# Projection stage reworked: Q and gMLP-V projected with 512-wide weights, the projection blocks reordered, and the RoPE and normalisation helper generalised

A Trainium2 kernel in Tile, reviewed for correctness before it was run.

## The reference

~~~python
import math
import jax, jax.numpy as jnp
from jax import lax
import numpy as np
D_MODEL = 1024
BATCH = 1
SEQ = 2048
DEPTH = 2
GRID_W = 64
CHUNK = 128
Q_BLOCK = 128
D_A = D_MODEL // 2
H_A = 8
HD_A = D_A // H_A
D_B = D_MODEL // 2
HEAD_DIM = 64
H_B = D_B // HEAD_DIM
KV_HEADS = 2
Q_PER_KV = H_B // KV_HEADS
D_KV = KV_HEADS * HEAD_DIM
ROPE_AXIS_DIM = HEAD_DIM // 2
ROPE_THETA = 10000.0
EPS = 1e-6
SPLITS = (D_A, D_A, D_A, D_B, D_KV, D_KV, D_B)
D_IN = sum(SPLITS)
D_MIX = D_A + D_B
kernel_name = "hybrid_gmlp_axial_gqa_encoder"
def rmsnorm(x, g):
    xf = x.astype(jnp.float32)
    y = xf * lax.rsqrt(jnp.mean(xf * xf, axis=-1, keepdims=True) + EPS)
    return (y * g.astype(jnp.float32)).astype(x.dtype)
def layernorm(x, g, b):
    xf = x.astype(jnp.float32)
    mu = jnp.mean(xf, axis=-1, keepdims=True)
    var = jnp.mean(jnp.square(xf - mu), axis=-1, keepdims=True)
    y = (xf - mu) * lax.rsqrt(var + EPS)
    return (y * g.astype(jnp.float32) + b.astype(jnp.float32)).astype(x.dtype)
def axial_rope_tables(seq_len):
    rows = seq_len // GRID_W
    row = jnp.broadcast_to(jnp.arange(rows, dtype=jnp.float32)[:, None], (rows, GRID_W)).reshape(-1)
    col = jnp.broadcast_to(jnp.arange(GRID_W, dtype=jnp.float32)[None, :], (rows, GRID_W)).reshape(-1)
    inv = ROPE_THETA ** (-jnp.arange(0, ROPE_AXIS_DIM, 2, dtype=jnp.float32) / ROPE_AXIS_DIM)
    ang_r = row[:, None] * inv[None, :]
    ang_c = col[:, None] * inv[None, :]
    return jnp.cos(ang_r), jnp.sin(ang_r), jnp.cos(ang_c), jnp.sin(ang_c)
def _rot_half(x, cos, sin):
    n = x.shape[-1] // 2
    c = cos[:, None, :].astype(x.dtype)
    s = sin[:, None, :].astype(x.dtype)
    x1, x2 = x[..., :n], x[..., n:]
    return jnp.concatenate([x1 * c - x2 * s, x2 * c + x1 * s], axis=-1)
def apply_axial_rope(x, tables):
    cr, sr, cc, sc = tables
    xr = _rot_half(x[..., :ROPE_AXIS_DIM], cr, sr)
    xc = _rot_half(x[..., ROPE_AXIS_DIM:], cc, sc)
    return jnp.concatenate([xr, xc], axis=-1)
def gmlp_group(u, v, ln_g, ln_b, ws, sb):
    b, s, _ = v.shape
    nc = s // CHUNK
    vn = layernorm(v, ln_g, ln_b).reshape(b, nc, CHUNK, H_A, HD_A)
    z = jnp.einsum('hij,bcjhd->bcihd', ws, vn) + sb.T[None, None, :, :, None]
    return u * z.reshape(b, s, D_A)
def gqa_axial_attention(q, k, v, qn_g, kn_g, tables):
    b, s, _ = q.shape
    q = rmsnorm(q.reshape(b, s, H_B, HEAD_DIM), qn_g)
    k = rmsnorm(k.reshape(b, s, KV_HEADS, HEAD_DIM), kn_g)
    v = v.reshape(b, s, KV_HEADS, HEAD_DIM)
    q = apply_axial_rope(q, tables)
    k = apply_axial_rope(k, tables)
    scale = HEAD_DIM ** -0.5
    nb = s // Q_BLOCK
    qb = q.reshape(b, nb, Q_BLOCK, KV_HEADS, Q_PER_KV, HEAD_DIM).transpose(1, 0, 2, 3, 4, 5)
    def attend(qblk):
        sc = jnp.einsum('bqkgd,bskd->bkgqs', qblk, k).astype(jnp.float32) * scale
        p = jax.nn.softmax(sc, axis=-1).astype(v.dtype)
        return jnp.einsum('bkgqs,bskd->bqkgd', p, v)
    o = lax.map(attend, qb)
    return o.transpose(1, 0, 2, 3, 4, 5).reshape(b, s, D_B)
def setup_inputs(seed: int = 0) -> dict:
    key = jax.random.key(seed)
    ks = jax.random.split(key, 12)
    f32 = jnp.float32
    x = jax.random.normal(ks[0], (BATCH, SEQ, D_MODEL), f32)
    w_in = jax.random.normal(ks[1], (DEPTH, D_MODEL, D_IN), f32) * D_MODEL ** -0.5
    w_out = jax.random.normal(ks[2], (DEPTH, D_MIX, D_MODEL), f32) * D_MIX ** -0.5
    pre_g = 1.0 + 0.05 * jax.random.normal(ks[3], (DEPTH, D_MODEL), f32)
    post_g = 1.0 + 0.05 * jax.random.normal(ks[4], (DEPTH, D_MODEL), f32)
    ln_a_g = 1.0 + 0.05 * jax.random.normal(ks[5], (DEPTH, D_A), f32)
    ln_a_b = 0.02 * jax.random.normal(ks[6], (DEPTH, D_A), f32)
    spatial_w = jax.random.normal(ks[7], (DEPTH, H_A, CHUNK, CHUNK), f32) * CHUNK ** -0.5
    spatial_b = 1.0 + 0.05 * jax.random.normal(ks[8], (DEPTH, H_A, CHUNK), f32)
    q_norm_g = 1.0 + 0.05 * jax.random.normal(ks[9], (DEPTH, HEAD_DIM), f32)
    k_norm_g = 1.0 + 0.05 * jax.random.normal(ks[10], (DEPTH, HEAD_DIM), f32)
    return {"x": x, "w_in": w_in, "w_out": w_out, "pre_g": pre_g, "post_g": post_g,
            "ln_a_g": ln_a_g, "ln_a_b": ln_a_b, "spatial_w": spatial_w, "spatial_b": spatial_b,
            "q_norm_g": q_norm_g, "k_norm_g": k_norm_g}
def reference(x, w_in, w_out, pre_g, post_g, ln_a_g, ln_a_b, spatial_w, spatial_b, q_norm_g, k_norm_g):
    seq_len = x.shape[1]
    tables = axial_rope_tables(seq_len)
    idx = list(np.cumsum(SPLITS)[:-1])
    for l in range(DEPTH):
        h = rmsnorm(x, pre_g[l])
        proj = jnp.einsum('bsd,de->bse', h, w_in[l])
        u_a, v_a, g_a, q, k, v, g_b = jnp.split(proj, idx, axis=-1)
        y_a = gmlp_group(u_a, v_a, ln_a_g[l], ln_a_b[l], spatial_w[l], spatial_b[l]) * jax.nn.silu(g_a)
        y_b = gqa_axial_attention(q, k, v, q_norm_g[l], k_norm_g[l], tables) * jax.nn.silu(g_b)
        y = jnp.concatenate([y_a, y_b], axis=-1)
        out = jnp.einsum('bse,ed->bsd', y, w_out[l])
        x = x + rmsnorm(out, post_g[l])
    return x
_drawn_inputs = setup_inputs
def setup_inputs(seed=0):
    import zlib
    import numpy as np
    out = dict(_drawn_inputs(seed))
    spreads = {}
    factors = {'ln_a_b': 3.579, 'q_norm_g': 8.0, 'k_norm_g': 8.0}
    for name, (base, spread) in spreads.items():
        noise = np.random.default_rng([zlib.crc32(name.encode()), seed]).standard_normal(out[name].shape)
        drawn = base * np.exp(spread * noise) if base else spread * noise
        out[name] = __import__('jax').numpy.asarray(drawn.astype(out[name].dtype))
    for name, factor in factors.items():
        out[name] = (out[name] * factor).astype(out[name].dtype)
    return out
~~~

## The kernel before

This version passed the check below.

Parts that the change does not touch are left out, as marked.

~~~python
from contextlib import ExitStack
import concourse.bass as bass
import concourse.tile as tile
from concourse import bass_utils, mybir
from concourse.bass import ds, ts
from concourse.masks import make_identity
from concourse._compat import with_exitstack
F32 = mybir.dt.float32
F32R = mybir.dt.float32r
F16 = mybir.dt.float16
I32 = mybir.dt.int32
AF = mybir.ActivationFunctionType
ALU = mybir.AluOpType
AX = mybir.AxisListType
PSUM = bass.MemoryType.PSUM
DRAM = bass.MemoryType.DRAM
P = 128
D = 1024
ND = D // P
GRP = 512
TPG = GRP // P
NH = 8
HD = 64
NKV = 2
EPS = 1e-6
WB = 256
C_U, C_VA, C_GA, C_Q, C_K, C_GB = 0, 512, 1024, 1536, 2048, 2304
RSQRT_MAGIC = float(0x5F3759DF)
EXP_SHIFT = 4.1588830833596715
EXP_BITS = 0x7F800000
V_TOP = float(268 << 23)
NORM_SCALE = -8192.0 / D ** 0.5
@with_exitstack
def encoder(ctx: ExitStack, tc, x, w_in, w_out, pre_g, post_g, ln_a_g, ln_a_b,
            spatial_w, spatial_b, q_norm_g, k_norm_g, rope, out):
    nc = tc.nc
    S = x.shape[1]
    DEPTH = w_in.shape[0]
    NT = S // P
    NG = S // GRP
    HN = 2
    HALF = min(2, NG)
    const = ctx.enter_context(tc.tile_pool(name="const", bufs=1))
    big = ctx.enter_context(tc.tile_pool(name="big", bufs=6))
    wp = ctx.enter_context(tc.tile_pool(name="wp", bufs=7))
    fp = ctx.enter_context(tc.tile_pool(name="fp", bufs=12))
    rowp = ctx.enter_context(tc.tile_pool(name="rowp", bufs=5))
    lay = ctx.enter_context(tc.tile_pool(name="lay", bufs=1))
    small = ctx.enter_context(tc.tile_pool(name="small", bufs=2))
    psum = ctx.enter_context(tc.tile_pool(name="psum", bufs=1, space=PSUM))
    dram = ctx.enter_context(tc.tile_pool(name="dram", bufs=1, space=DRAM))
    def big_t(shape, name, dt=F32R):
        return big.tile(shape, dt, name=name, tag="big")
    def w_t(shape, name, dt=F32R):
        return wp.tile(shape, dt, name=name, tag="w")
    def f_t(name, n=GRP, dt=F32):
        return fp.tile([P, n], dt, name=name, tag="f")
    def row_t(name, shape=(P, D), dt=F32):
        return rowp.tile(list(shape), dt, name=name, tag="row")
    def ps_t(name):
        return psum.tile([P, GRP], F32, name=name, tag="ps", bufs=7)
# ... lines 62 to 69 left out
    PE, ACT, DVE, POOL = Pinned(nc.tensor), Pinned(nc.scalar), Pinned(nc.vector), Pinned(nc.gpsimd)
    ident = const.tile([P, P], F32, name="ident")
    make_identity(nc, ident)
    ones1 = const.tile([1, P], F32, name="ones1")
    nc.vector.memset(ones1, 1.0)
    two = const.tile([P, 32], F32, name="two")
# ... lines 76 to 79 left out
    one_h = const.tile([P, 32], F16, name="one_h")
    nc.vector.memset(one_h, 1.0)
    ws_d = dram.tile([P, 2, NH * P], F32, name="ws_d")
    xn_d = [[dram.tile([P, D], F32, name=f"xn_{l}_{t}") for t in range(NT)] for l in range(DEPTH - 1)]
    q_d = [dram.tile([NH, 2, HD, GRP], F16, name=f"q_d{g}") for g in range(NG)]
    m_d = [dram.tile([NH, 2, GRP], F16, name=f"m_d{g}") for g in range(NG)]
    gb_d = [dram.tile([P, TPG, NH * HD], F32, name=f"gb_d{g}") for g in range(NG)]
    y_d = [dram.tile([P, ND, 2, GRP], F32, name=f"y_d{g}") for g in range(NG)]
    h_d = [dram.tile([P, D], F32, name=f"h_d{t}") for t in range(HN * TPG)]
    a_d = [dram.tile([P, D], F32, name=f"a_d{j}") for j in range(TPG)]
    z_d = [dram.tile([P, 4, GRP], F32, name=f"z_d{g}") for g in range(NG)]
    def x_src(l, t):
        return x[0, t * P:(t + 1) * P, :] if l == 0 else xn_d[l - 1][t]
    def x_dst(l, t):
        return out[0, t * P:(t + 1) * P, :] if l == DEPTH - 1 else xn_d[l][t]
    def rsqrt_steps(ms, n, tag, v):
        y = small.tile([P, n], F32, name="rs_y", tag=f"rs_y{tag}")
        t = small.tile([P, n], F32, name="rs_t", tag=f"rs_t{tag}")
        steps = [lambda: v.tensor_scalar(y.bitcast(I32), ms.bitcast(I32), -0.5, RSQRT_MAGIC, ALU.mult, ALU.add)]
        for _ in range(3):
            steps += [lambda: v.tensor_tensor(t, y, y, ALU.mult),
                      lambda: v.scalar_tensor_tensor(t, t, -0.5, ms, ALU.mult, ALU.mult),
                      lambda: v.scalar_tensor_tensor(y, t, 1.5, y, ALU.add, ALU.mult)]
        return y, steps
    def rsqrt_row_steps(ss, z, tag, v):
        m = small.tile([P, 1], F32, name="rs_m", tag=f"rs_m{tag}")
        t = small.tile([P, 1], F32, name="rs_t", tag=f"rs_t{tag}")
# ... lines 107 to 111 left out
        return steps
    def rsqrt(ms, n, tag):
        y, steps = rsqrt_steps(ms, n, tag, nc.vector)
        for f in steps:
            f()
# ... lines 117 to 119 left out
    class Background:
# ... lines 121 to 123 left out
        def add(self, delay, f):
            self.jobs.append((self.now + delay, f))
            self.jobs.sort(key=lambda j: j[0])
        def tick(self):
            self.now += 1
            for _ in range(2):
                if self.jobs and self.jobs[0][0] <= self.now:
                    self.jobs.pop(0)[1]()
        def flush(self):
            while self.jobs:
                self.jobs.pop(0)[1]()
    sums = psum.tile([P, GRP], F32, name="sums")
    bg = Background()
    PASSES = ((0, 0), (0, 1), (1, 0))
    class Project:
# ... lines 139 to 142 left out
        def norm_row(self):
            self.g_row = lay.tile([P, D], F32, name="g_row")
            nc.sync.dma_start(self.g_row, pre_g[self.l].partition_broadcast(P))
            nc.scalar.mul(self.g_row, self.g_row, 1.0 / NORM_SCALE)
        def begin(self):
            self.w_kv = self.split_w(self.load_w([C_K]), 2)
        def gains(self):
            l = self.l
            self.two = lay.tile([P, 32], F32, name="two_v")
            self.gain_q = lay.tile([P, 2, HD], F32, name="gain_q")
            self.gain_k = lay.tile([P, 2, HD], F32, name="gain_k")
            for gain, src in ((self.gain_k, k_norm_g), (self.gain_q, q_norm_g)):
                nc.sync.dma_start(gain[:, 0, :], src[l].partition_broadcast(P))
                gv = gain[:, 1, :].rearrange("p (a h i) -> p a h i", a=2, h=2)
                sv = src[l].rearrange("(a h i) -> a h i", a=2, h=2)
                for h in range(2):
                    nc.sync.dma_start(gv[:, :, h, :], sv[:, 1 - h, :].partition_broadcast(P))
            top = small.tile([P, 2], F32, name="g_top")
            e = small.tile([P, 1], F32, name="g_exp")
            inv = small.tile([P, 1], F32, name="g_inv")
# ... lines 163 to 169 left out
            nc.vector.tensor_scalar(self.gain_k, self.gain_k, inv, None, ALU.mult)
            nc.vector.tensor_scalar(self.gain_q, self.gain_q, e, HD ** -0.5, ALU.mult, ALU.mult)
        def spatial_weights(self):
            l = self.l
            self.lng = lay.tile([P, 4], F32, name="lng")
            nc.sync.dma_start(self.lng, ln_a_g[l].rearrange("(t p) -> p t", p=P))
            self.zbias = lay.tile([P, 4, P], F32, name="zbias")
            wsT = row_t("wsT")
            for hf in range(2):
                raw = f_t("fa")
                nc.sync.dma_start(raw.rearrange("p (g j) -> p g j", g=4),
                                  spatial_w[l, 4 * hf:4 * hf + 4].rearrange("g i j -> i g j"))
                hi = f_t("fh", dt=F32R)
                lo = f_t("fl", dt=F32R)
                def t(hf=hf, raw=raw, hi=hi, lo=lo):
                    ps = ps_t("pt")
                    for g in range(4):
                        PE.transpose(ps[:, g * P:(g + 1) * P], raw[:, g * P:(g + 1) * P], ident)
                    sl = slice(hf * GRP, (hf + 1) * GRP)
                    nc.vector.tensor_copy(wsT[:, sl], ps)
                    nc.scalar.copy(hi, wsT[:, sl])
                    nc.gpsimd.tensor_tensor(lo, wsT[:, sl], hi.bitcast(F32), ALU.subtract)
                    nc.sync.dma_start(ws_d[:, 0, sl], hi.bitcast(F32))
                    nc.sync.dma_start(ws_d[:, 1, sl], lo.bitcast(F32))
                bg.add(WS_DELAY + 2 * hf, t)
            lnb = f_t("fb")
            nc.sync.dma_start(lnb, ln_a_b[l].partition_broadcast(P))
            sb = row_t("sb_row", (1, D))
            nc.sync.dma_start(sb, spatial_b[l:l + 1].rearrange("o g i -> o (g i)"))
            for c in range(4):
                def b(c=c):
                    ps = ps_t("pt")
                    PE.matmul(ps[:, 0:2 * P], lnb[:, c * P:(c + 1) * P], wsT[:, 2 * c * P:(2 * c + 2) * P],
                              start=True, stop=False)
                    PE.matmul(ps[:, 0:2 * P], ones1, sb[:, 2 * c * P:(2 * c + 2) * P], start=False, stop=True)
                    nc.vector.tensor_copy(self.zbias[0:HD, c, :], ps[0:HD, 0:P])
                    nc.vector.tensor_copy(self.zbias[HD:P, c, :], ps[HD:P, P:2 * P])
                bg.add(WS_DELAY + 8 + 2 * c, b)
        def load_w(self, cols):
            raw = w_t([P, ND, WB], "w_raw", F32)
            n = WB // len(cols)
            for i, c in enumerate(cols):
                nc.sync.dma_start(raw[:, :, i * n:(i + 1) * n],
                                  w_in[self.l, :, c:c + n].rearrange("(d p) e -> p d e", p=P))
            return raw
        def split_w(self, raw, n=4):
            hi = w_t([P, ND, WB], "w_hi")
            lo = w_t([P, ND, WB], "w_lo")
            for d in range(0, ND, n):
                sl = slice(d, d + n)
                nc.scalar.copy(hi[:, sl], raw[:, sl])
                nc.vector.tensor_tensor(lo[:, sl], raw[:, sl], hi.bitcast(F32)[:, sl], ALU.subtract)
            return hi, lo
        def hT_jobs(self, g, tail=False):
            hT = [big_t([P, 2, ND // 2, GRP], "hT") for _ in range(2)]
            xs = [None] * TPG
            act, dve = (ACT, DVE) if tail else (nc.scalar, nc.vector)
            def prep(j):
                def f():
                    done = self.l > 0 and g < HN
                    src = h_d[g * TPG + j] if done else x_src(self.l, g * TPG + j)
                    if done:
                        xs[j] = xt = [f_t("x_h") for _ in range(2)]
                        for i in range(2):
                            nc.sync.dma_start(xt[i], src[:, i * GRP:(i + 1) * GRP])
                        return
                    row = row_t("x_t")
                    xs[j] = xt = [row[:, 0:GRP], row[:, GRP:D]]
                    nc.sync.dma_start(row, src)
                    if self.g_row is None:
                        self.norm_row()
                    junk = ps_t("sq")
                    parts = small.tile([P, 2], F32, name="ss_x", bufs=4)
                    for i in range(2):
                        nc.scalar.activation(junk, xt[i], AF.Square, accum_out=parts[:, i:i + 1])
                    z = small.tile([P, 1], F32, name="rs_x", bufs=4)
                    for f in rsqrt_row_steps(parts, z, "x", nc.vector):
                        f()
                    for i in range(2):
                        nc.vector.scalar_tensor_tensor(xt[i], xt[i], z, self.g_row[:, i * GRP:(i + 1) * GRP],
                                                       ALU.mult, ALU.mult)
                return f
            def trans(j, q):
                def f():
                    ps = ps_t("pt").rearrange("p (d t) -> p d t", d=4)
                    for d in range(4):
                        PE.transpose(ps[:, d, :], xs[j][q][:, d * P:(d + 1) * P], ident)
                    sl = slice(j * P, (j + 1) * P)
                    act.copy(hT[q][:, 0, :, sl], ps)
                    dve.tensor_tensor(hT[q][:, 1, :, sl], ps, hT[q].bitcast(F32)[:, 0, :, sl], ALU.subtract)
                return f
            return hT, [prep(j) for j in range(TPG)], [trans(j, q) for j in range(TPG) for q in range(2)]
        def proj_tok(self, hT, j, w, ps=None, c0=0):
            if ps is None:
                ps = ps_t("pp")
            n = 0
            for a, b in PASSES:
                for d in range(ND):
                    PE.matmul(ps[:, c0:c0 + WB], hT[d // 4][:, a, d % 4, j * P:(j + 1) * P], w[b][:, d, :],
                              start=(n == 0), stop=(n == 3 * ND - 1))
                    n += 1
                bg.tick()
            return ps
        def proj_ch(self, hT, w, c0):
            ps = ps_t("pp")
            n = 0
            for a, b in PASSES:
                for d in range(ND):
                    PE.matmul(ps, w[b][:, d, c0:c0 + P], hT[d // 4][:, a, d % 4, :],
                              start=(n == 0), stop=(n == 3 * ND - 1))
                    n += 1
                    if n % 4 == 0:
                        bg.tick()
            return ps
        def rope_rows(self, g, gain):
            cs = f_t("fa").rearrange("p (t a d) -> p t a d", t=TPG, a=2)
            nc.sync.dma_start(cs.rearrange("p t a d -> p t (a d)"),
                              rope[g * GRP:(g + 1) * GRP, :].rearrange("(t p) e -> p t e", p=P))
            nc.gpsimd.tensor_tensor(cs, cs, gain.unsqueeze(1).broadcast_to([P, TPG, 2, HD]), ALU.mult)
            return cs
        def norm_rope(self, banks, n, tb):
            ms = small.tile([P, len(banks), 2, n], F32, name="ms_q", tag=f"ms_q{n}")
            for i, src in enumerate(banks):
                sq = f_t("fb").rearrange("p (t h d) -> p t h d", t=2, d=HD)[:, :, 0:n]
                nc.scalar.activation(sq, src, AF.Square)
                nc.vector.tensor_reduce(ms[:, i], sq, AX.X, ALU.add)
            msf = ms.rearrange("p b t h -> p (b t h)")
            nc.vector.tensor_scalar(msf, msf, 1.0 / HD, EPS, ALU.mult, ALU.add)
            rs = rsqrt(msf, len(banks) * 2 * n, f"q{n}").rearrange("p (b t h) -> p b t h", t=2, h=n)
            outs = []
            for i, src in enumerate(banks):
                qn, t1, t2 = [f_t("fc").rearrange("p (t h d) -> p t h d", t=2, d=HD)[:, :, 0:n] for _ in range(3)]
                nc.vector.tensor_tensor(qn, src, rs[:, i].unsqueeze(3).broadcast_to([P, 2, n, HD]), ALU.mult)
                tbi = tb[:, 2 * i:2 * i + 2]
                nc.gpsimd.tensor_tensor(t1, qn, tbi[:, :, 0:1, :].broadcast_to([P, 2, n, HD]), ALU.mult)
                for c in range(0, HD, 32):
                    for lo, hi in ((c, c + 16), (c + 16, c)):
                        nc.vector.tensor_tensor(t2[:, :, :, lo:lo + 16], qn[:, :, :, hi:hi + 16],
                                                tbi[:, :, 1:2, lo:lo + 16].broadcast_to([P, 2, n, 16]), ALU.mult)
                nc.vector.tensor_tensor(qn, t1, t2, ALU.add)
                outs.append(qn)
            return outs
        def banked(self, hT, w):
            banks = []
            for i in range(TPG // 2):
                ps = self.proj_tok(hT, 2 * i, w)
                banks.append(self.proj_tok(hT, 2 * i + 1, w, ps, WB))
            return banks
        def do_kv(self, g, banks):
            k_st, k_lo, v32, _ = self.kv
            b4 = [ps.rearrange("p (t h d) -> p t h d", t=2, d=HD) for ps in banks]
            for i, ps in enumerate(b4):
                t = g * TPG + 2 * i
                nc.scalar.copy(v32[:, t:t + 2], ps[:, :, 2:4])
            krs = self.norm_rope([ps[:, :, 0:2] for ps in b4], NKV, self.rope_rows(g, self.gain_k))
            for i, kr in enumerate(krs):
                kk = f_t("kk").rearrange("p (n a d) -> p n a d", a=2, d=HD)
                for j in range(2):
                    nc.scalar.copy(kk[:, NKV * j:NKV * (j + 1)], kr[:, j].unsqueeze(2).broadcast_to([P, NKV, 2, HD]))
                    def trans(t=g * TPG + 2 * i + j, j=j, kk=kk):
                        pk = ps_t("pt")
                        for k in range(NKV):
                            PE.transpose(pk[:, k * P:(k + 1) * P], kk[:, NKV * j + k], ident)
                        pk = pk[:, 0:NKV * P].rearrange("p (k s) -> p k s", k=NKV)
                        tt = slice(t * P, (t + 1) * P)
                        nc.scalar.copy(k_st[:, :, tt], pk)
                        nc.vector.tensor_tensor(k_lo[0:HD, :, tt], pk[0:HD], k_st[0:HD, :, tt], ALU.subtract)
                    bg.add(KK_DELAY + 2 * (2 * i + j), trans)
        def do_q(self, g, banks, b):
            qrs = self.norm_rope([ps.rearrange("p (t h d) -> p t h d", t=2, d=HD) for ps in banks], 4,
                                 self.rope_rows(g, self.gain_q))
            for i, qr in enumerate(qrs):
                def trans(i=i, qr=qr):
                    ps = ps_t("pt").rearrange("p (k t) -> p k t", k=2)
                    for t in range(2):
                        for k in range(2):
                            PE.transpose(ps[:, k, t * P:(t + 1) * P], qr[:, t, 2 * k:2 * k + 2, :], ident)
                    hi = f_t("fh", dt=F16).rearrange("p (k t) -> p k t", k=2)
                    lo = f_t("fl", dt=F16).rearrange("p (k t) -> p k t", k=2)
                    nc.scalar.copy(hi, ps)
                    nc.vector.tensor_tensor(lo, ps, hi, ALU.subtract)
                    for a, part in enumerate((hi, lo)):
                        for h in range(2):
                            dst = q_d[g][4 * b + h:4 * b + 4:2, a, :, i * 2 * P:(i + 1) * 2 * P]
                            nc.sync.dma_start(dst.rearrange("k d t -> d k t"),
                                              part[h * HD:(h + 1) * HD])
                bg.add(Q_DELAY + 2 * i, trans)
        def do_va(self, g, vs, ws):
            mv = small.tile([P, TPG, 2], F32, name="mv_v")
            ms = small.tile([P, TPG], F32, name="ms_v")
            for j, v in enumerate(vs):
                st = small.tile([P, 6], F32, name="st_v")
                nc.vector.bn_stats(st, v)
                nc.vector.bn_aggr(mv[:, j], st)
            nc.vector.tensor_scalar_add(ms, mv[:, :, 1], EPS)
            rs = rsqrt(ms, TPG, "v")
            for j, vh in enumerate(vs):
                nc.vector.tensor_scalar(vh, vh, mv[:, j, 0:1], rs[:, j:j + 1], ALU.subtract, ALU.mult)
                s = Obj()
                def split(s=s, vh=vh):
                    s.hi = f_t("fh", dt=F32R)
                    s.lo = f_t("fl", dt=F32R)
                    nc.scalar.copy(s.hi, vh)
                    nc.gpsimd.tensor_tensor(s.lo, vh, s.hi.bitcast(F32), ALU.subtract)
                def mix(c, s=s, j=j):
                    if c == 0:
                        s.zt = f_t("fb").rearrange("p (c i) -> p c i", c=4)
                    pz = ps_t("pt")
                    cs, gs = slice(c * P, (c + 1) * P), slice(2 * c * P, (2 * c + 2) * P)
                    PE.matmul(pz[:, 0:WB], s.hi[:, cs], ws[0][:, gs], start=True, stop=False)
                    PE.matmul(pz[:, 0:WB], s.hi[:, cs], ws[1][:, gs], start=False, stop=False)
                    PE.matmul(pz[:, 0:WB], s.lo[:, cs], ws[0][:, gs], start=False, stop=True)
                    for h in range(2):
                        r = slice(h * HD, (h + 1) * HD)
# ... lines 384 to 386 left out
                    if c == 3:
                        nc.sync.dma_start(z_d[g][:, :, j * P:(j + 1) * P], s.zt)
                bg.add(1 + 5 * j, split)
                for c in range(4):
                    bg.add(VA_DELAY + 5 * j + c, lambda c=c, mix=mix: mix(c))
        def do_gate(self, g, c, pg, pu):
            z = f_t("fb")
            nc.sync.dma_start(z, z_d[g][:, c, :])
            th = f_t("fa")
            nc.scalar.activation(th, pg, AF.Tanh, scale=0.5)
            nc.vector.scalar_tensor_tensor(th, th, 1.0, pg, ALU.add, ALU.mult)
            nc.vector.tensor_tensor(th, pu, th, ALU.mult)
            nc.vector.scalar_tensor_tensor(th, th, 0.5, z, ALU.mult, ALU.mult)
            hi = f_t("fh", dt=F32R)
            lo = f_t("fl", dt=F32R)
            nc.scalar.copy(hi, th)
            nc.gpsimd.tensor_tensor(lo, th, hi.bitcast(F32), ALU.subtract)
            nc.sync.dma_start(y_d[g][:, c, 0], hi.bitcast(F32))
            nc.sync.dma_start(y_d[g][:, c, 1], lo.bitcast(F32))
        def do_gb(self, g, banks, b):
            for i, ps in enumerate(banks):
                th = f_t("fa")
                nc.scalar.activation(th, ps, AF.Tanh, scale=0.5)
                nc.vector.scalar_tensor_tensor(th, th, 1.0, ps, ALU.add, ALU.mult)
                nc.sync.dma_start(gb_d[g][:, 2 * i:2 * i + 2, b * WB:(b + 1) * WB],
                                  th.rearrange("p (t e) -> p t e", t=2))
        def scale_v(self):
            v32, v16 = self.kv[2:]
            top = small.tile([P, 2], F32, name="v_top")
            row = small.tile([1, 1], F32, name="v_row")
            e = small.tile([P, 1], F32, name="v_exp")
# ... lines 418 to 420 left out
            def spread():
                ps = ps_t("pt")
                PE.transpose(ps[0:1, 0:P], top[:, 0:1], ident)
                nc.vector.tensor_reduce(row, ps[0:1, 0:P], AX.X, ALU.max)
            def spread_row():
                self.top = ps_t("pt")
                PE.matmul(self.top[:, 0:1], ones1, row, start=True, stop=True)
            def scale():
                nc.vector.tensor_copy(e, self.top[:, 0:1])
# ... lines 430 to 434 left out
            def apply(i):
                def f():
                    t = slice(4 * i, 4 * i + 4)
                    hi = v16[:, t, :, 0:HD]
                    nc.scalar.activation(hi, v32[:, t], AF.Copy, scale=e)
                    nc.vector.scalar_tensor_tensor(v16[:, t, :, HD:2 * HD], v32[:, t], e, hi, ALU.mult, ALU.subtract)
                return f
            bg.add(6, spread)
            bg.add(11, spread_row)
            bg.add(13, scale)
            for i in range(NT // 4):
                bg.add(14 + i, apply(i))
        def run(self, kv, first, last_jobs, first_wo):
            self.kv = kv
            hTs = {0: first}
            halves = [list(range(h, min(h + HALF, NG))) for h in range(0, NG, HALF)]
            w_kv = self.w_kv
            for n, gs in enumerate(halves):
                if len(gs) > 1:
                    hTs[gs[1]], preps, trans = self.hT_jobs(gs[1])
                    late = self.l == 0 and n == 0
                    for j, f in enumerate(preps):
                        if late:
                            bg.add(8 + j, f)
                        else:
                            f()
                    for m, f in enumerate(trans):
                        bg.add((13 if late else T_DELAY) + 3 * m // 2, f)
                if n == 0:
                    self.gains()
                w = self.split_w(self.load_w([C_Q]))
                for i, g in enumerate(gs):
                    if i == 0:
                        for f in self.stores:
                            f()
                        self.stores = []
                    if i == len(gs) - 1:
                        raw = self.load_w([C_Q + WB])
                    self.do_kv(g, self.banked(hTs[g], w_kv))
                    if i == len(gs) - 1:
                        w_next = self.split_w(raw)
                        raw = self.load_w([C_VA])
                    self.do_q(g, self.banked(hTs[g], w), 0)
                if n == 0:
                    self.spatial_weights()
                w = w_next
                for i, g in enumerate(gs):
                    self.do_q(g, self.banked(hTs[g], w), 1)
                    if i == 0:
                        w_next = self.split_w(raw)
                w = w_next
                raw = self.load_w([C_VA + WB])
                ws = [row_t("ws", dt=F32R) for _ in range(2)]
                for i in range(2):
                    nc.sync.dma_start(ws[i].bitcast(F32), ws_d[:, i])
                w = [w, self.split_w(raw)]
                raw = self.load_w([C_GB])
                for g in gs:
                    vs = []
                    for j in range(TPG):
                        ps = self.proj_tok(hTs[g], j, w[0])
                        self.proj_tok(hTs[g], j, w[1], ps, WB)
                        v = f_t("fv")
                        nc.scalar.copy(v, ps)
                        vs.append(v)
                    self.do_va(g, vs, ws)
                w = self.split_w(raw)
                blocks = [[C_GB + WB]] + [[C_GA + c * P, C_U + c * P] for c in range(4)]
                if n + 1 < len(halves):
                    blocks.append([C_K])
                if n + 1 == len(halves):
                    self.scale_v()
                    last_jobs()
                for b in range(2):
                    raw = self.load_w(blocks.pop(0))
                    for i, g in enumerate(gs):
                        self.do_gb(g, self.banked(hTs[g], w), b)
                        if i == 0:
                            w_next = self.split_w(raw)
                    w = w_next
                for c in range(4):
                    raw = self.load_w(blocks.pop(0)) if blocks else None
                    for i, g in enumerate(gs):
                        if i == len(gs) - 1 and c == 3 and n + 1 < len(halves):
                            g2 = halves[n + 1][0]
                            hTs[g2], preps, trans = self.hT_jobs(g2)
                            for j in range(TPG):
                                preps[j]()
                            for m, f in enumerate(trans):
                                bg.add(6 + 2 * m, f)
                        pg = self.proj_ch(hTs[g], w, 0)
                        pu = self.proj_ch(hTs[g], w, P)
                        self.do_gate(g, c, pg, pu)
                        if i == 0 and c == 3 and n + 1 == len(halves):
                            hTs[g] = None
                            first_wo()
                        if i == 0 and raw is not None:
                            w_next = self.split_w(raw)
                    w = w_next
                w_kv = w
                bg.flush()
    KK_DELAY = 20
    Q_DELAY = 16
    PRE = 8
    SHARE_0 = 15
    SHARE = 15
    T_DELAY = 9
    VA_DELAY = 9
    LAG = 3
    LAG_LO = 3
    BATCH = 8
    N_HI = 12
    N_F = 4
    N_LO = 12
    LAST_0 = 5
    LAST_1 = 12
    WS_DELAY = 18
    def attend(l, kv, nxt):
# ... lines 553 to 555 left out
        def wout_steps(cs, act, dve):
            for b in range(2):
                wo[b].append(big_t([P, ND // 2, D], "wo"))
            def step(c, hf):
                def f():
                    if hf == 0:
                        step.raw = row_t("wo_raw")
                        nc.sync.dma_start(step.raw, w_out[l, c * P:(c + 1) * P, :])
                    sl = slice(hf * GRP, (hf + 1) * GRP)
                    hi = wo[0][c // 4][:, c % 4, sl]
                    act.copy(hi, step.raw[:, sl])
                    dve.tensor_tensor(wo[1][c // 4][:, c % 4, sl], step.raw[:, sl], hi.bitcast(F32), ALU.subtract)
                return f
            return [step(c, hf) for c in cs for hf in range(2)]
        units = [(qb, h) for qb in range(NG) for h in range(NH)]
        later = {}
        def at(k, f):
            later.setdefault(k, []).append(f)
        state = [Obj() for _ in units]
        pairs = [Obj() for _ in range(len(units) // 2)]
        def load_qm(u):
            qb, h = units[u]
            s = state[u]
            s.qm = f_t("q_m", dt=F16)
            nc.sync.dma_start(s.qm, q_d[qb][h].rearrange("a d t -> (a d) t"))
            s.mx = small.tile([P, TPG, NG], F32, name="mx", bufs=3)
        def load_q(u):
            qb, h = units[u]
            s = state[u]
            s.qs = f_t("q_st", dt=F16)
            nc.sync.dma_start(s.qs, q_d[qb][h].rearrange("a d t -> (a d) t"))
            s.q2 = f_t("q2", dt=F16)
            nc.sync.dma_start(s.q2[0:HD], q_d[qb][h, 0])
            nc.sync.dma_start(s.q2[HD:HD + 2], m_d[qb][h])
        def max_step(u, n, pe, dve):
            s = state[u]
            j, c = n // NG, n % NG
            kv = units[u][1] // (NH // NKV)
            ps = ps_t("pmax")
            pe.matmul(ps, s.qm[:, j * P:(j + 1) * P], k_st[:, kv, c * GRP:(c + 1) * GRP], start=True, stop=True)
            dve.tensor_reduce(s.mx[:, j, c:c + 1], ps, AX.X, ALU.max)
        def max_row(u, dve):
            s = state[u]
            s.m = small.tile([P, TPG], F32, name="m_neg", bufs=3)
            dve.tensor_reduce(s.m, s.mx, AX.X, ALU.max, negate=True)
        def stack_max(u, pe, act, dve):
            s = state[u]
            qb, h = units[u]
            ps = ps_t("t2")
            pe.transpose(ps[0:TPG, 0:P], s.m, ident)
            for i in range(2):
                rows = small.tile([TPG, P], F16, name="m_rows", bufs=4)
                if i == 0:
                    hi = rows
                    act.activation(rows, ps[0:TPG, 0:P], AF.Copy, bias=EXP_SHIFT)
                else:
                    dve.scalar_tensor_tensor(rows, ps[0:TPG, 0:P], EXP_SHIFT, hi, ALU.add, ALU.subtract)
                nc.sync.dma_start(m_d[qb][h, i].rearrange("(t p) -> t p", p=P), rows)
        def finish(u, k):
# ... lines 615 to 618 left out
            def half():
                if side == 0:
                    pr.o = f_t("o_pair")
                ACT.copy(pr.o[r], s.po[o])
            def whole():
                DVE.tensor_tensor(pr.o[r], s.po[r], pr.o[r], ALU.add)
            def den_t():
                s.ds = f_t("den")
                DVE.transpose(s.ds, sums)
            def den():
                s.pd = ps_t("pd")
                rows = s.ds.rearrange("p (t c j) -> p t c j", c=4, j=32)
                for c in range(4):
                    PE.matmul(s.pd[32 * c:32 * c + 32, 0:TPG], layers[l].two, rows[:, :, c, 0], start=True, stop=True)
            def rden():
                s.rd = small.tile([P, TPG], F32, name="rden")
                DVE.reciprocal(s.rd, s.pd[:, 0:TPG])
            def gate():
                gv = pr.gb[:, :, r]
                DVE.tensor_tensor(gv, gv, s.rd.unsqueeze(2).broadcast_to([P, TPG, HD]), ALU.mult)
            def gate_t():
                pr.pg = ps_t("pg")
                for j in range(TPG):
                    PE.transpose(pr.pg[:, j * P:(j + 1) * P], pr.gb[:, j, :], ident)
            def mul():
                DVE.tensor_tensor(pr.o, pr.pg, pr.o, ALU.mult)
            def split():
                y_hi = f_t("y_hi", dt=F32R)
                y_lo = f_t("y_lo", dt=F32R)
                ACT.copy(y_hi, pr.o)
# ... lines 649 to 708 left out
        def out_steps(qb):
            loads, bodies = [], []
            for j in range(TPG):
# ... lines 712 to 718 left out
                def begin(s=s, t=t):
# ... lines 720 to 722 left out
                    s.ss = small.tile([P, 2], F32, name="ss_o", bufs=4)
# ... lines 724 to 749 left out
        def last_steps():
# ... lines 751 to 763 left out
            def load_part(i):
                def f():
                    while post_queue:
                        post_queue.pop(0)()
                    for j in (2 * i, 2 * i + 1):
                        tiles[j].o = row_t("o_t")
                        nc.sync.dma_start(tiles[j].o, a_d[j])
                        tiles[j].ss = small.tile([P, 2], F32, name="ss_o", bufs=4)
# ... lines 772 to 825 left out
        def post_steps(s, t, last=False):
            z = small.tile([P, 1], F32, name="rs_o", bufs=4)
# ... lines 828 to 844 left out
            if nxt is not None and t < HN * TPG:
                ss = small.tile([P, 2], F32, name="ss_o", bufs=4)
                zh = small.tile([P, 1], F32, name="rs_o", bufs=4)
# ... lines 848 to 1035 left out
_INS = ['x', 'w_in', 'w_out', 'pre_g', 'post_g', 'ln_a_g', 'ln_a_b', 'spatial_w', 'spatial_b',
# ... lines 1037 to 1048 left out
def kernel(**inputs):
# ... lines 1050 to 1059 left out
    for name, a in given:
        arrays[f"in_{name}_dram"] = a
        args.append(nc.dram_tensor(f"in_{name}_dram", a.shape, _mybir.dt.from_np(a.dtype), kind="ExternalInput").ap())
    args.append(nc.dram_tensor("out_0_dram", shape, _mybir.dt.float32, kind="ExternalOutput").ap())
# ... lines 1064 to 1068 left out
~~~

## The change

The Q and VA projections now use the full 512-column weight block as the moving operand, so a 128-token tile fills one PSUM bank in 24 matmuls instead of 48. `load_wide` brings the weights in as four 4 KiB row pieces, and `split_wide` turns them into two hi and two lo tiles of the usual weight size. `norm_rope` handles one token tile with eight heads per bank and needs only two rotated multiplies there. The gate, V-scaling, spatial-weight and attention-prologue work is moved around so that weight loads and background jobs stay hidden behind matmuls.

~~~diff
--- before.py
+++ after.py
@@ -219,8 +219,21 @@
                 sl = slice(d, d + n)
                 nc.scalar.copy(hi[:, sl], raw[:, sl])
                 nc.vector.tensor_tensor(lo[:, sl], raw[:, sl], hi.bitcast(F32)[:, sl], ALU.subtract)
             return hi, lo
+        def load_wide(self, c):
+            raws = [row_t("w_piece", (P, 2, 2 * WB)) for _ in range(ND // 2)]
+            for q, raw in enumerate(raws):
+                nc.sync.dma_start(raw, w_in[self.l, q * 2 * P:(q + 1) * 2 * P, c:c + 2 * WB]
+                                  .rearrange("(d p) e -> p d e", p=P))
+            return raws
+        def split_wide(self, raws):
+            parts = [[w_t([P, ND // 2, 2 * WB], name) for _ in range(2)] for name in ("w_hi", "w_lo")]
+            for q, raw in enumerate(raws):
+                hi, lo = [part[q // 2][:, q % 2 * 2:q % 2 * 2 + 2] for part in parts]
+                nc.scalar.copy(hi, raw)
+                nc.vector.tensor_tensor(lo, raw, hi.bitcast(F32), ALU.subtract)
+            return parts
         def hT_jobs(self, g, tail=False):
             hT = [big_t([P, 2, ND // 2, GRP], "hT") for _ in range(2)]
             xs = [None] * TPG
             act, dve = (ACT, DVE) if tail else (nc.scalar, nc.vector)
@@ -269,8 +282,19 @@
                               start=(n == 0), stop=(n == 3 * ND - 1))
                     n += 1
                 bg.tick()
             return ps
+        def proj_wide(self, hT, j, w):
+            ps = ps_t("pp")
+            n = 0
+            for a, b in PASSES:
+                for d in range(ND):
+                    PE.matmul(ps, hT[d // 4][:, a, d % 4, j * P:(j + 1) * P], w[b][d // 4][:, d % 4, :],
+                              start=(n == 0), stop=(n == 3 * ND - 1))
+                    n += 1
+                    if n % 4 == 0:
+                        bg.tick()
+            return ps
         def proj_ch(self, hT, w, c0):
             ps = ps_t("pp")
             n = 0
             for a, b in PASSES:
@@ -287,26 +311,38 @@
                               rope[g * GRP:(g + 1) * GRP, :].rearrange("(t p) e -> p t e", p=P))
             nc.gpsimd.tensor_tensor(cs, cs, gain.unsqueeze(1).broadcast_to([P, TPG, 2, HD]), ALU.mult)
             return cs
         def norm_rope(self, banks, n, tb):
-            ms = small.tile([P, len(banks), 2, n], F32, name="ms_q", tag=f"ms_q{n}")
+            T = banks[0].shape[1]
+            def heads(name):
+                return f_t(name).rearrange("p (t h d) -> p t h d", t=T, d=HD)[:, :, 0:n]
+            def quarters(t):
+                return t[:, 0].rearrange("p h (c s i) -> p h c s i", c=2, s=2)
+            ms = small.tile([P, len(banks), T, n], F32, name="ms_q", tag=f"ms_q{n}")
             for i, src in enumerate(banks):
-                sq = f_t("fb").rearrange("p (t h d) -> p t h d", t=2, d=HD)[:, :, 0:n]
+                sq = heads("fb")
                 nc.scalar.activation(sq, src, AF.Square)
                 nc.vector.tensor_reduce(ms[:, i], sq, AX.X, ALU.add)
             msf = ms.rearrange("p b t h -> p (b t h)")
             nc.vector.tensor_scalar(msf, msf, 1.0 / HD, EPS, ALU.mult, ALU.add)
-            rs = rsqrt(msf, len(banks) * 2 * n, f"q{n}").rearrange("p (b t h) -> p b t h", t=2, h=n)
+            rs = rsqrt(msf, len(banks) * T * n, f"q{n}").rearrange("p (b t h) -> p b t h", t=T, h=n)
             outs = []
             for i, src in enumerate(banks):
-                qn, t1, t2 = [f_t("fc").rearrange("p (t h d) -> p t h d", t=2, d=HD)[:, :, 0:n] for _ in range(3)]
-                nc.vector.tensor_tensor(qn, src, rs[:, i].unsqueeze(3).broadcast_to([P, 2, n, HD]), ALU.mult)
-                tbi = tb[:, 2 * i:2 * i + 2]
-                nc.gpsimd.tensor_tensor(t1, qn, tbi[:, :, 0:1, :].broadcast_to([P, 2, n, HD]), ALU.mult)
-                for c in range(0, HD, 32):
-                    for lo, hi in ((c, c + 16), (c + 16, c)):
-                        nc.vector.tensor_tensor(t2[:, :, :, lo:lo + 16], qn[:, :, :, hi:hi + 16],
-                                                tbi[:, :, 1:2, lo:lo + 16].broadcast_to([P, 2, n, 16]), ALU.mult)
+                qn, t1, t2 = [heads("fc") for _ in range(3)]
+                nc.vector.tensor_tensor(qn, src, rs[:, i].unsqueeze(3).broadcast_to([P, T, n, HD]), ALU.mult)
+                tbi = tb[:, T * i:T * i + T]
+                nc.gpsimd.tensor_tensor(t1, qn, tbi[:, :, 0:1, :].broadcast_to([P, T, n, HD]), ALU.mult)
+                if T == 1:
+                    q5, t5 = quarters(qn), quarters(t2)
+                    b5 = quarters(tbi[:, :, 1:2, :])
+                    for h in range(2):
+                        nc.vector.tensor_tensor(t5[:, :, :, h], q5[:, :, :, 1 - h],
+                                                b5[:, :, :, h].broadcast_to([P, n, 2, 16]), ALU.mult)
+                else:
+                    for c in range(0, HD, 32):
+                        for lo, hi in ((c, c + 16), (c + 16, c)):
+                            nc.vector.tensor_tensor(t2[:, :, :, lo:lo + 16], qn[:, :, :, hi:hi + 16],
+                                                    tbi[:, :, 1:2, lo:lo + 16].broadcast_to([P, T, n, 16]), ALU.mult)
                 nc.vector.tensor_tensor(qn, t1, t2, ALU.add)
                 outs.append(qn)
             return outs
         def banked(self, hT, w):
@@ -334,17 +370,18 @@
                         tt = slice(t * P, (t + 1) * P)
                         nc.scalar.copy(k_st[:, :, tt], pk)
                         nc.vector.tensor_tensor(k_lo[0:HD, :, tt], pk[0:HD], k_st[0:HD, :, tt], ALU.subtract)
                     bg.add(KK_DELAY + 2 * (2 * i + j), trans)
-        def do_q(self, g, banks, b):
-            qrs = self.norm_rope([ps.rearrange("p (t h d) -> p t h d", t=2, d=HD) for ps in banks], 4,
-                                 self.rope_rows(g, self.gain_q))
-            for i, qr in enumerate(qrs):
-                def trans(i=i, qr=qr):
+        def do_q(self, g, banks, i, tb):
+            qrs = self.norm_rope([ps.rearrange("p (t h d) -> p t h d", t=1, d=HD) for ps in banks], NH,
+                                 tb[:, 2 * i:2 * i + 2])
+            for b in range(2):
+                def trans(b=b):
                     ps = ps_t("pt").rearrange("p (k t) -> p k t", k=2)
-                    for t in range(2):
+                    for t, qr in enumerate(qrs):
                         for k in range(2):
-                            PE.transpose(ps[:, k, t * P:(t + 1) * P], qr[:, t, 2 * k:2 * k + 2, :], ident)
+                            h = 4 * b + 2 * k
+                            PE.transpose(ps[:, k, t * P:(t + 1) * P], qr[:, 0, h:h + 2, :], ident)
                     hi = f_t("fh", dt=F16).rearrange("p (k t) -> p k t", k=2)
                     lo = f_t("fl", dt=F16).rearrange("p (k t) -> p k t", k=2)
                     nc.scalar.copy(hi, ps)
                     nc.vector.tensor_tensor(lo, ps, hi, ALU.subtract)
@@ -352,9 +389,9 @@
                         for h in range(2):
                             dst = q_d[g][4 * b + h:4 * b + 4:2, a, :, i * 2 * P:(i + 1) * 2 * P]
                             nc.sync.dma_start(dst.rearrange("k d t -> d k t"),
                                               part[h * HD:(h + 1) * HD])
-                bg.add(Q_DELAY + 2 * i, trans)
+                bg.add(Q_DELAY + 2 * b, trans)
         def do_va(self, g, vs, ws):
             mv = small.tile([P, TPG, 2], F32, name="mv_v")
             ms = small.tile([P, TPG], F32, name="ms_v")
             for j, v in enumerate(vs):
@@ -461,58 +498,59 @@
                     for m, f in enumerate(trans):
                         bg.add((13 if late else T_DELAY) + 3 * m // 2, f)
                 if n == 0:
                     self.gains()
-                w = self.split_w(self.load_w([C_Q]))
+                w = self.split_wide(self.load_wide(C_Q))
                 for i, g in enumerate(gs):
                     if i == 0:
                         for f in self.stores:
                             f()
                         self.stores = []
-                    if i == len(gs) - 1:
-                        raw = self.load_w([C_Q + WB])
                     self.do_kv(g, self.banked(hTs[g], w_kv))
                     if i == len(gs) - 1:
-                        w_next = self.split_w(raw)
-                        raw = self.load_w([C_VA])
-                    self.do_q(g, self.banked(hTs[g], w), 0)
-                if n == 0:
-                    self.spatial_weights()
+                        raw = self.load_w([C_GB])
+                    if n == 0 and i == len(gs) - 1:
+                        self.spatial_weights()
+                    tb = self.rope_rows(g, self.gain_q)
+                    for j in range(0, TPG, 2):
+                        self.do_q(g, [self.proj_wide(hTs[g], j + k, w) for k in range(2)], j // 2, tb)
+                        if i == len(gs) - 1 and j == 0:
+                            w_next = self.split_w(raw)
                 w = w_next
+                raws = self.load_wide(C_VA)
+                if n + 1 == len(halves):
+                    self.scale_v()
                 for i, g in enumerate(gs):
-                    self.do_q(g, self.banked(hTs[g], w), 1)
+                    self.do_gb(g, self.banked(hTs[g], w), 0)
                     if i == 0:
-                        w_next = self.split_w(raw)
+                        w_next = self.split_wide(raws)
                 w = w_next
-                raw = self.load_w([C_VA + WB])
                 ws = [row_t("ws", dt=F32R) for _ in range(2)]
                 for i in range(2):
                     nc.sync.dma_start(ws[i].bitcast(F32), ws_d[:, i])
-                w = [w, self.split_w(raw)]
-                raw = self.load_w([C_GB])
-                for g in gs:
+                raw = self.load_w([C_GB + WB])
+                for i, g in enumerate(gs):
+                    if n + 1 == len(halves) and i == len(gs) - 1:
+                        last_jobs()
                     vs = []
                     for j in range(TPG):
-                        ps = self.proj_tok(hTs[g], j, w[0])
-                        self.proj_tok(hTs[g], j, w[1], ps, WB)
+                        ps = self.proj_wide(hTs[g], j, w)
                         v = f_t("fv")
                         nc.scalar.copy(v, ps)
                         vs.append(v)
                     self.do_va(g, vs, ws)
-                w = self.split_w(raw)
-                blocks = [[C_GB + WB]] + [[C_GA + c * P, C_U + c * P] for c in range(4)]
+                    if i == 0:
+                        w_next = self.split_w(raw)
+                w = w_next
+                blocks = [[C_GA + c * P, C_U + c * P] for c in range(4)]
                 if n + 1 < len(halves):
                     blocks.append([C_K])
-                if n + 1 == len(halves):
-                    self.scale_v()
-                    last_jobs()
-                for b in range(2):
-                    raw = self.load_w(blocks.pop(0))
-                    for i, g in enumerate(gs):
-                        self.do_gb(g, self.banked(hTs[g], w), b)
-                        if i == 0:
-                            w_next = self.split_w(raw)
-                    w = w_next
+                raw = self.load_w(blocks.pop(0))
+                for i, g in enumerate(gs):
+                    self.do_gb(g, self.banked(hTs[g], w), 1)
+                    if i == 0:
+                        w_next = self.split_w(raw)
+                w = w_next
                 for c in range(4):
                     raw = self.load_w(blocks.pop(0)) if blocks else None
                     for i, g in enumerate(gs):
                         if i == len(gs) - 1 and c == 3 and n + 1 < len(halves):
~~~

## The check

The check is the build for the chip, then a run in the instruction-level simulator with its race detector on. The run must end, and the outputs must be finite and agree with the reference within bounds. The ways it can end:

A. it passes
B. a data race: two accesses to the same memory (SBUF, PSUM or DRAM) that nothing orders, a PSUM bank conflict among them
C. a semaphore race: a wait that different increments can meet, or an increment or clear that is not ordered with a wait and can change what the wait sees
D. deadlock or hang: instructions wait on each other for ever, whether the build finds the cycle, the simulator stops, or the run times out
E. NaN or inf turns up in an output or on the way
F. wrong values: finite, but they differ from the reference by more than the check allows
G. a read of memory that was never written or still holds another tile's data, or an access out of bounds
H. the build refuses the kernel: no space, an operand or instruction that the hardware rules do not allow, or a check of the builder such as low-precision accumulation
I. the chip stops the program with an error

## The review, before the run

**Weight indexing.** Piece q holds rows `q * 2 * P` onward as two d-slices, stored in `part[q // 2][:, q % 2 * 2:...]`. `proj_wide` reads `w[b][d // 4][:, d % 4, :]`. For d = 2q+r these are the same slice. Columns 1536–2047 are Q and 512–1023 are VA, so both are right. The output is 512 fp32, one bank, with one start and one stop.

**norm_rope with T = 1.**
- The bank is [P,1,8,64], `ms` is [P,2,1,8], and `rs` regroups with t=1, h=8.
- `tb[:, 2*i:2*i+2]` then `tb[:, T*i:T*i+T]` picks token 2i+k, which matches `j + k`.
- `t5[..h] = q5[..1-h] * b5[..h]` equals the old (lo, hi) pairs and covers all 64 columns, so nothing in `t2` stays unwritten.
- Operands have three free dims, as the K path already had.
- K keeps T = 2 and its old code.

**do_q.** Head `4*b + 2*k` goes to slot k. `q_d[g][4*b+h:4*b+4:2, ..., i*2P]` receives heads 4b+h and 4b+2+h. The closure's `i` is now an argument and `b` is bound by default, so there is no late binding.

**w slots (7 × 8 KiB; the wide tile is the same 8 KiB).**
- Start: kv 2 + Q 4 = 6.
- GB raw makes 7.
- GB split: Q 4 + raw 1 + 2 = 7, with kv last read earlier.
- VA split: GB 2 + VA 4 = 6, with Q finished.
- VA loop: 4 + raw 1 + 2 = 7.

Every release needed belongs to work earlier in the code.

**row slots (5).** This is the place that deserves least trust.
- In the second half, four `x_t` rows are live when `load_wide(C_Q)` wants four more. Their transposes run at ticks 9–19, partly after the first `proj_wide` at tick 13.
- One slot is still free. Each piece is released by its own copy and subtract, which use unpinned `nc.scalar` and `nc.vector` and need no later piece. The four pieces can cycle through that one slot, so this is slow but not circular.
- In the first half, `sb_row` and `wsT` overlap `load_wide(C_VA)`. Their `b` jobs fall at ticks 26–32 after `spatial_weights`, inside the GB projection that uses no VA weight.

**f slots (12).**
- Worst `do_q` (last group, n = 0): kk 2, raw 2, lnb 1, tb 1 = 6. Adding qn0 and then qn1, t1, t2 makes 10, once t1 and t2 of the first bank are gone.
- Layer 1, first group: x_h 5 + kk 2 + tb 1 = 8 before the remaining transposes free the x_h tiles.
- VA overlap peaks at 10, for example v3, hi1, lo1, zt1, hi2, lo2, hi3, lo3 and two new v. With two `q_m` tiles from the attention prologue, which is hidden, that would be 12. A further request would wait on `mix(1,3)` one tick later, which does not depend on it.

**Order of bg jobs.**
- `ws_d` is written at +18 and +20 and read 48 ticks later.
- Q transposes finish 18 ticks after `do_q`; `last_jobs` comes 48 ticks after the last one.
- K transposes end at +26, long before.
- `z_d`: mixes end at +27. The last group's first `do_gate` comes at +48 and the first group's at +60 after its own `do_va`.
- The tick count from `last_jobs` to the end of the half is 144, as before (24+24+96 against 48+96).
- `hT` of the second group needs 23 ticks and gets 36.

**scale_v** moves after the last `do_kv`, so `v32` is fully written; its jobs run in the GB block.

**Blocks list.** One pop before the loop and four in it match 4 + `[C_K]`. In the last half the final `raw` is None and guarded.

**PSUM.** `do_q` holds two banks, VA one, and the background takes transient ones from seven. Ticks inside an accumulation touch other banks, as in `proj_ch`.

**Numerics.** The same three passes run in the same order per element, and the rotation and norm are unchanged.

A 0.82, B 0.01, C 0.01, D 0.09, E 0.01, F 0.02, G 0.02, H 0.02, I 0.00

Forecast: A

## The result

The version passed the check. It also gave the right result on a Trainium2 chip.

## An earlier try

An earlier version of this change read memory that it had not written, or went out of bounds:

~~~text
RuntimeError: Attempt to read data for sbuf tensor hT_255 (id: 38) accessed memory that's uninitialized
~~~

From that version to this one:

~~~diff
--- before.py
+++ after.py
@@ -500,26 +500,26 @@
                 if n == 0:
                     self.gains()
                 w = self.split_wide(self.load_wide(C_Q))
                 for i, g in enumerate(gs):
                     if i == 0:
                         for f in self.stores:
                             f()
                         self.stores = []
                     self.do_kv(g, self.banked(hTs[g], w_kv))
-                raw = self.load_w([C_GB])
-                if n == 0:
-                    self.spatial_weights()
-                for i, g in enumerate(gs):
+                    if i == len(gs) - 1:
+                        raw = self.load_w([C_GB])
+                    if n == 0 and i == len(gs) - 1:
+                        self.spatial_weights()
                     tb = self.rope_rows(g, self.gain_q)
                     for j in range(0, TPG, 2):
                         self.do_q(g, [self.proj_wide(hTs[g], j + k, w) for k in range(2)], j // 2, tb)
-                        if i == 0 and j == 0:
+                        if i == len(gs) - 1 and j == 0:
                             w_next = self.split_w(raw)
                 w = w_next
                 raws = self.load_wide(C_VA)
                 if n + 1 == len(halves):
                     self.scale_v()
                 for i, g in enumerate(gs):
                     self.do_gb(g, self.banked(hTs[g], w), 0)
                     if i == 0:
                         w_next = self.split_wide(raws)
~~~

## Why

**The transposed activations `hT` of the second group decide this.** They are written by background jobs, and nothing but code order puts a job before its reader. A job enters the code when `bg.tick()` or `bg.flush()` pops it. A projection traced earlier reads a tile that no instruction has yet written.

In layer 0's first half, `late` is true, so the eight transpose jobs fall due at `13 + 3 * m // 2`, that is ticks 13, 14, 16, 17, 19, 20, 22 and 23.

The earlier try ran `do_kv` for every group before any Q. Each `do_kv` needs four `proj_tok` calls of three ticks, so the second group's first matmul came after 12 ticks. No transpose was due by then. It stopped with "accessed memory that's uninitialized" on an `hT` tile.

By the same count the other trips, with `T_DELAY = 9`, would just have got by. Their jobs fall at 9 to 19, and each token tile's two jobs come before its `proj_tok`. So the count points at layer 0's first half. The message names no trip.

This version does K and then Q for one group at a time. Before the second group's `do_kv` come 12 ticks of K and four `proj_wide` calls of six ticks: 36 in all, and the last transpose job falls due at 23. The version before the change had 12 + 12 = 24, one tick past the last job; counted by token tile it had more, since the first tile's jobs fall due at 13 and 14.

**Other tick deadlines were recounted and hold.**
- `spatial_weights` is called after the last group's `do_kv`, and its jobs store `ws_d` at +18 and +20. `ws_d` is loaded 48 ticks after the call: 24 of Q and 24 of GB.
- `mix` stores `z_d` by `VA_DELAY + 5 * j + c`, at most +27. The last group's first `do_gate` comes at +48.
- Q transposes end at +18 after their `do_q`. `last_jobs` comes 48 ticks after the last one.

Moving the `ws_d` or `z_d` load earlier by more than its margin would put it in the code before its store (not run). What `last_jobs` reads is in lines left out.

**Weight layout.** `split_wide` puts piece q at `part[q // 2][:, q % 2 * 2:q % 2 * 2 + 2]`, and `proj_wide` reads `w[b][d // 4][:, d % 4, :]`. With d = 2q + r they agree. Two slices exchanged here would give finite wrong values (not run).

**Rotation and heads.** `t5[:, :, :, h]` takes `q5[:, :, :, 1 - h]`, so each half of a rotary pair comes from the other and both halves of `t2` are written. `trans(b=b)` binds its loop variable. Without that binding, both delayed jobs would serve heads 4 to 7 (not run).

**PSUM.** One wide output is 512 fp32 columns, exactly one bank as the Trainium skill's PSUM page gives it. Its 24 matmuls carry one start and one stop.

**Slots.** Wide weight tiles have the old tile's size, and the count peaks at seven of seven. The four `w_piece` rows may have to cycle through a single free slot. Each is released by its own copy and subtract, which need no later piece. The build and run completed, so no cycle arose.

**What stays open.** The two versions differ in several moves at once: the merged loops, the place of `spatial_weights`, and the GB load and split. No run isolates one of them. That the merging cured the fault rests on the tick count and the tile named in the message. How near the `f` pool comes to its limit is not shown, since part of its use is in lines left out.

## On a chip

The stated result, not the simulator pass, is what shows that this version is right on a Trainium2 chip. The check counts a PSUM bank conflict among the races it looks for. The skill's PSUM page says that PSUM data and its written-bits persist between kernels; whether the simulator run covers what an earlier kernel left there is not shown. Whether the change made the kernel faster is not shown.

## The review in hindsight

The forecast was right, and the step that matters most is "`hT` of the second group needs 23 ticks and gets 36." It is the very count on which the earlier try failed, with 12 ticks where the first transpose falls due at 13.

The review stated it in one line without its working (12 of K plus 24 of Q). It did not note that the code before the change had only 24. It named the row slots as least worthy of trust and gave D 0.09 against G 0.02. The earlier try shows that a reader traced before its background writer was a real risk of this rework; it says nothing about the row slots.

One phrase is loose: "`ws_d` is written at +18 and +20 and read 48 ticks later" should say 48 ticks after the `spatial_weights` call, so 28 after the last store. The conclusion is unaffected.

The w-slot, weight-index and rotation checks were worked from the code and stand.

## What to carry to other kernels

Where a kernel interleaves delayed jobs by counting ticks, reordering the foreground can change which job is traced before which reader. Recount, for each job, the ticks between its `add` and the first read of what it writes, and do so separately for trips that use a longer delay. Splitting one loop into two, so that a second group's first stage directly follows the first group's, can use up the whole margin. The earlier try here read an unwritten `hT` tile, by the tick count in that way.
